# A change to a kernel

A Trainium2 kernel in raw Bass. Each change is traced through the code before it is run; then its result is given, and at the end why.

## The inputs

From the reference program:

~~~python
D_MODEL = 1024
BATCH = 1
SEQ = 512
DEPTH = 1
HEAD_DIM = 64
MOBA_HEADS = 8
MOBA_WIDTH = MOBA_HEADS * HEAD_DIM
MOBA_BLOCK = 256
MOBA_TOPK = 3
MOBA_Q_BLOCK = 64
ALIBI_MAX = 8.0
GLA_HEADS = 4
GLA_DK = 64
GLA_DV = 128
GLA_KEY_WIDTH = GLA_HEADS * GLA_DK
GLA_VAL_WIDTH = GLA_HEADS * GLA_DV
GLA_GATE_RANK = 16
GLA_GATE_TAU = 16.0
GLA_CHUNK = 64
MIX_WIDTH = MOBA_WIDTH + GLA_VAL_WIDTH
PROJ_WIDTH = 3 * MOBA_WIDTH + 2 * GLA_KEY_WIDTH + 2 * GLA_VAL_WIDTH + GLA_GATE_RANK
N_EXPERTS = 32
TOP_K = 4
D_EXPERT = D_MODEL
SWIGLU_ALPHA = 1.702
SWIGLU_LIMIT = 7.0
MOE_ROW_BLOCK = 128
PLE_DIM = 256
EPS = 1e-6
kernel_name = 'hybrid_moba_gla_moe_ple'
_drawn_inputs = setup_inputs
def setup_inputs(seed: int = 0) -> dict:
    key = jax.random.key(seed)
    ks = jax.random.split(key, 19)
    L = DEPTH
    def nrm(k, shape, scale):
        return jax.random.normal(k, shape, jnp.float32) * scale
    return {
        'x': nrm(ks[0], (BATCH, SEQ, D_MODEL), 1.0),
        'p': nrm(ks[1], (DEPTH, BATCH, SEQ, PLE_DIM), 1.0),
        'g_mix': 1.0 + nrm(ks[2], (L, D_MODEL), 0.01),
        'w_in': nrm(ks[3], (L, D_MODEL, PROJ_WIDTH), D_MODEL ** -0.5),
        'w_gla_gate': nrm(ks[4], (L, GLA_GATE_RANK, GLA_KEY_WIDTH), GLA_GATE_RANK ** -0.5),
        'b_gla_gate': nrm(ks[5], (L, GLA_KEY_WIDTH), 0.1),
        'g_gla_norm': 1.0 + nrm(ks[6], (L, GLA_DV), 0.01),
        'w_out': nrm(ks[7], (L, MIX_WIDTH, D_MODEL), MIX_WIDTH ** -0.5),
        'g_ffn': 1.0 + nrm(ks[8], (L, D_MODEL), 0.01),
        'w_router': nrm(ks[9], (L, D_MODEL, N_EXPERTS), D_MODEL ** -0.5),
        'b_router': nrm(ks[10], (L, N_EXPERTS), 0.01),
        'w1': nrm(ks[11], (L, N_EXPERTS, D_MODEL, 2 * D_EXPERT), D_MODEL ** -0.5),
        'b1': nrm(ks[12], (L, N_EXPERTS, 2 * D_EXPERT), 0.01),
        'w2': nrm(ks[13], (L, N_EXPERTS, D_EXPERT, D_MODEL), D_EXPERT ** -0.5),
        'b2': nrm(ks[14], (L, N_EXPERTS, D_MODEL), 0.01),
        'w_ple_gate': nrm(ks[15], (L, D_MODEL, D_MODEL), D_MODEL ** -0.5),
        'w_ple_proj': nrm(ks[16], (L, PLE_DIM, D_MODEL), PLE_DIM ** -0.5),
        'g_ple': 1.0 + nrm(ks[17], (L, D_MODEL), 0.01),
        'g_final': 1.0 + nrm(ks[18], (D_MODEL,), 0.01),
    }
def setup_inputs(seed=0):
    import zlib
    import numpy as np
    out = dict(_drawn_inputs(seed))
    spreads = {}
    factors = {'g_gla_norm': 12.562,
     'b1': 25.215,
     'b2': 96.544,
     'g_ple': 200.0,
     'g_final': 199.029,
     'g_mix': 2.981,
     'g_ffn': 11.529,
     'b_router': 13.264}
    for name, (base, spread) in spreads.items():
        noise = np.random.default_rng([zlib.crc32(name.encode()), seed]).standard_normal(out[name].shape)
        drawn = base * np.exp(spread * noise) if base else spread * noise
        out[name] = __import__('jax').numpy.asarray(drawn.astype(out[name].dtype))
    for name, factor in factors.items():
        out[name] = (out[name] * factor).astype(out[name].dtype)
    return out
~~~

## The kernel

This version passes the check below. Parts that the changes do not touch are left out, as marked.

~~~python
from contextlib import ExitStack
import concourse.bass as bass
from concourse import mybir
F32 = mybir.dt.float32
I32 = mybir.dt.int32
U32 = mybir.dt.uint32
U8 = mybir.dt.uint8
F32R = mybir.dt.float32r
ALU = mybir.AluOpType
ACT = mybir.ActivationFunctionType
AX = mybir.AxisListType
P = 128
SEQ = 512
D = 1024
NT = SEQ // P
NC = D // P
HD = 64
MH = 8
# ... lines 19 to 24 left out
CAP = 96
# ... lines 26 to 31 left out
EPS = 1e-6
# ... lines 33 to 35 left out
HRING = 4
PLE = 256
# ... lines 38 to 41 left out
def hybrid_layer(nc, x, p, g_mix, w_in, w_gla_gate, b_gla_gate, g_gla_norm, w_out, g_ffn, w_router, b_router,
                 w1, b1, w2, b2, w_ple_gate, w_ple_proj, g_ple, g_final, out):
    ctx = ExitStack()
    with ctx:
        def sb(name, shape, dt=F32):
            return ctx.enter_context(nc.sbuf_tensor(name, shape, dt))
        def sem(name):
            return ctx.enter_context(nc.semaphore(name))
        f_rows = nc.dram_tensor("f_rows", (SEQ + CAP, D), F32, kind="Internal").ap()
        y_sums = nc.dram_tensor("y_sums", (NZ * CAP, D), F32, kind="Internal").ap()
        def scope(*shapes):
            with ExitStack() as held_here:
                return [held_here.enter_context(nc.sbuf_tensor(name, shape, dt)) for name, shape, dt in shapes]
        aTl, _, PWh, aTh = scope(("aTl", [P, NC, SEQ], F32R), ("skip0", [P, 24576 - NC * SEQ], F32),
                                 ("PWh", [P, NC, 512], F32R), ("aTh", [P, NC, SEQ], F32R))
        _, HL = scope(("skip3", [P, 8192], F32), ("HL", [P, HRING, 2, 2048], F32R))
        W = sb("W", [P, 24576])
        def in_w(at, *shape):
            n = 1
            for s in shape:
                n *= s
            v = W[:, at:at + n]
            return v.rearrange("p (a b) -> p a b", a=shape[0]) if len(shape) == 2 else v
# ... lines 65 to 85 left out
        ident = sb("ident", [P, P])
        before = sb("before", [P, P])
# ... lines 88 to 91 left out
        mhalf = sb("mhalf", [P, 8])
# ... lines 93 to 97 left out
        ss = sb("ss", [P, 8])
        rstd = sb("rstd", [P, 8])
# ... lines 100 to 129 left out
        dist, chunk_ok, wag, wgate, wr, AT, OMS, M, wst = scope(
            ("dist", [P, 1280], F32),
            ("chunk_ok", [P, GH, P], U8),
            ("wag", [P, NC, RANK], F32), ("wgate", [RANK, 256], F32), ("wr", [P, NC, NE], F32),
            ("AT", [P, 512], F32), ("OMS", [P, 512], F32), ("M", [P, 6656], F32),
            ("wst", [P, 2, NC, 512], F32))
        AT, OMS = AT[:], OMS[:]
        wide = OMS.rearrange("p (t e) -> p t e", t=NT)
# ... lines 138 to 147 stand in the diff
        keep = M[:, 128:640]
        agT = M[0:RANK, 2048:2560]
# ... lines 150 to 154 left out
        prod = M[:, 512:1024].rearrange("p (a e) -> p a e", e=NE)
        ohJ = M[:, 1024:2560].rearrange("p (a j) -> p a j", j=CAP)
# ... lines 157 to 163 stand in the diff
            ("T1", [CAP, 512], F32), ("T2", [CAP, 512], F32), ("SIG", [CAP, 512], F32),
# ... lines 165 to 189 stand in the diff
        x_in = [sem(f"x_in{t}") for t in range(NT)]
# ... lines 191 to 198 left out
        ple_ld = sem("ple_ld")
# ... lines 200 to 226 left out
        kt_ready = sem("kt_ready")
        gla_kq = sem("gla_kq")
        kv_done = sem("kv_done")
        st_ready = sem("st_ready")
# ... lines 231 to 250 left out
        wo_done = sem("wo_done")
        h_ready = sem("h_ready")
# ... lines 253 to 260 left out
        lg_out = sem("lg_out")
# ... lines 262 to 270 left out
        pt2_done = sem("pt2_done")
# ... lines 272 to 277 stand in the diff
        blocks_done = sem("blocks_done")
# ... lines 279 to 354 left out
        def load_chunk(sp, b, k, e, slot=None):
            if k in (4, 5, 10, 11):
                f = 512 + 256 * (k - 4) if k < 6 else 256 * (k - 10)
                src = w2[0, bass.ds(e, 1), f:f + 256, :]
            else:
                c, n = 256 * (k % 6), 1024 * (k // 6)
                src = w1[0, bass.ds(e, 1), c:c + 256, n:n + 1024]
            slot = k % WRING if slot is None else slot
            sp.dma_start(w_slot(slot).rearrange("p (c n) -> p c n", c=2),
                         src.rearrange("o (c p) n -> p (o c) n", p=P)).then_inc(w_in_s[slot], 16)
# ... lines 365 to 377 left out
        def _(sp):
            for t in range(NT):
                sp.dma_start(H[:, t], x[0, t * P:(t + 1) * P, :]).then_inc(x_in[t], 16)
            for i in range(6):
                if i >= 1:
                    sp.wait_ge(p_lo, 4 * i)
                sp.dma_start(wst[:, 0], w_in_v[:, :, CH[i][1]:CH[i][1] + 512]).then_inc(wst_in[0], 16)
            sp.wait_ge(zero_ready, 1)
            sp.dma_start(y_sums.rearrange("(i r) n -> r i n", r=CAP), zero.unsqueeze(1).to_broadcast([CAP, NZ, D])).then_inc(y_zeroed, 16)
            sp.dma_start(f_rows[SEQ:, :], zero).then_inc(y_zeroed, 16)
            wo_v = w_out[0].rearrange("(c p) n -> p c n", p=P)
# ... lines 389 to 394 stand in the diff
                        sp.dma_start(H[:, t], x[0, t * P:(t + 1) * P, :]).then_inc(x_back, 16)
# ... lines 396 to 409 stand in the diff
            for r in range(4):
                sp.dma_start(b1raw[r * NE:(r + 1) * NE, :], b1[0, :, r * 512:(r + 1) * 512]).then_inc(bias_in, 16)
            sp.dma_start(b2s, b2[0]).then_inc(b2_in, 16)
# ... lines 413 to 419 stand in the diff
            sp.dma_start(gple, g_ple[0].partition_broadcast(P)).then_inc(gple_in, 16)
# ... lines 421 to 441 left out
            sp.dma_start(gfin, g_final.partition_broadcast(P)).then_inc(gfin_in, 16)
# ... lines 443 to 448 left out
        def _(pool):
            made = [0]
            def link(ins):
                made[0] += 1
                ins.then_inc(pool_step, 1)
                pool.wait_ge(pool_step, made[0])
# ... lines 455 to 467 left out
            for t in range(NT):
                pool.wait_ge(x_rstd, t + 1)
                pool.tensor_tensor(rstd[:, t:t + 1], ss[:, t:t + 1], mhalf[:, 0:1], ALU.pow).then_inc(rstd_ready, 1)
# ... lines 471 to 497 left out
            def go_rstd(t):
                pool.wait_ge(go_ss, t + 1)
                pool.tensor_tensor(rsg[:], ssg[:], mhalf[:, 0:GH], ALU.pow).then_inc(go_rs, 1)
            def h_rstd(t):
                pool.wait_ge(h_ms, t + 1)
# ... lines 503 to 508 stand in the diff
            def gather(b):
                if b > 0:
                    pool.wait_ge(xt_done, b)
                pool.indirect_dma_start(XG[:], None, f_rows, bass.IndirectOffsetOnAxis(ap=row_of[:, b:b + 1].bitcast(U32), axis=0)).then_inc(xg_in, 16)
            pool.wait_ge(row_ready, 2)
            pool.wait_ge(f_stored, 16 * NT)
# ... lines 515 to 527 stand in the diff
            def add_block(b):
# ... lines 529 to 532 left out
            def scale_ple(i):
                t, w = i // GPARTS, D // GPARTS
# ... lines 535 to 541 stand in the diff
                    pool.wait_ge(tab_ready, 1)
                gather(b + 2)
# ... lines 544 to 552 left out
            pool.tensor_tensor(held[:], tok[0:1, 0:1], tok[0:1, 0:1], ALU.add).then_inc(blocks_done, 1)
            pool.wait_ge(blocks_done, 1)
            pool.iota(tok_row, [[1, SEQ]], base=0, channel_multiplier=0, allow_small_or_imprecise_dtypes=True).then_inc(tok_row_ready, 1)
            for t in range(NT):
                pool.wait_ge(h3_ms, t + 1)
                pool.tensor_tensor(rstd[:, 6:7], ss[:, 6:7], mhalf[:, 0:1], ALU.pow).then_inc(h3_rs, 1)
        @block.scalar
        def _(act):
# ... lines 561 to 564 left out
            for t in range(NT):
                act.wait_ge(x_in[t], 16)
                act.activation(xs[:, t], H[:, t], ACT.Square, accum_out=ss[:, t:t + 1]).then_inc(ms_ready, 1)
            act.wait_ge(small_in, 64)
            act.activation(wagh[:], wag[:], ACT.Copy).then_inc(wag_hi, 1)
            act.wait_ge(turned_out, 1)
            for g in range(NC):
                act.wait_ge(proj, g + 1)
                act.activation(aTh[:, g], ps[:, g], ACT.Copy, scale=vc[:, g:g + 1]).then_inc(proj_out, 1)
            def upper(i):
                act.wait_ge(wst_in[0], 16 * (i + 1))
                for k in range(4):
# ... lines 577 to 582 left out
                    act.activation(PWh[:, 2 * k:2 * k + 2], wst[:, 0, 2 * k:2 * k + 2], ACT.Copy).then_inc(p_hi, 1)
# ... lines 584 to 604 left out
            act.activation(eG, G, ACT.Exp, scale=1.0 / TAU).then_inc(eg_ready, 1)
            act.activation(tmpG, G, ACT.Exp, scale=-1.0 / TAU).then_inc(eg_neg, 1)
# ... lines 607 to 611 left out
            act.activation(ktail, ktail, ACT.Exp, scale=1.0 / TAU).then_inc(dg_exp, 1)
# ... lines 613 to 620 left out
            for hp in range(2):
                act.wait_ge(proj, GRP["ktok"] + hp + 1)
                act.activation(ktok[:, :, hp * P:(hp + 1) * P], ps[:, (GRP["ktok"] + hp) % 4].rearrange("p (t f) -> p t f", t=NT),
                               ACT.Copy).then_inc(proj_out, 1)
# ... lines 625 to 628 left out
            for t in range(NT):
# ... lines 630 to 635 left out
                act.activation(rg[:, t], ps[:, g % 4], ACT.Copy).then_inc(sig_r, 1)
                act.activation(tmpG[:, 0], ps[:, g % 4], ACT.Sigmoid).then_inc(proj_out, 1)
            def expo(u):
                act.wait_ge(m_ready, u + 1)
                n = (u // MH + 1) * P
                act.activation(Pm[:, u % 4, 0:n], Pm[:, u % 4, 0:n], ACT.Exp, bias=nmax[:, u:u + 1],
                               accum_out=rsum[:, u:u + 1]).then_inc(p_exp, 1)
            def pt_copy(u):
                act.wait_ge(pt_done, u + 1)
                if u >= 2:
# ... lines 646 to 651 stand in the diff
                    act.wait_ge(y_zeroed, 32)
                else:
                    act.wait_ge(f_stored, 16 * t)
                act.activation(F, H[:, t], ACT.Square, accum_out=ss[:, 4:5]).then_inc(h_ss, 1)
# ... lines 656 to 658 left out
            for t in range(NT):
                for j in range(MH // 2 + 1):
# ... lines 661 to 669 stand in the diff
                            act.wait_ge(tg_done, t)
                        act.activation(ON, ps[:, 1], ACT.Square).then_inc(go_sq, 1)
                    if t >= 1 and j == MH // 2 - 1:
                        h_square(t - 1)
                act.wait_ge(tg_done, t + 1)
                act.activation(actT[:, 4:8, t * P:(t + 1) * P], ps[:, 2].rearrange("p (c q) -> p c q", c=4), ACT.Copy,
                               scale=vc[:, 18:19]).then_inc(tg_out, 1)
                act.wait_ge(pv_done, (t + 1) * MH)
                act.activation(actT[:, 0:4, t * P:(t + 1) * P], ps[:, 0].rearrange("p (c q) -> p c q", c=4), ACT.Copy).then_inc(tm_out, 1)
                if t >= 1:
                    store_f(t - 1)
            def split_hi(b, k, tail_k=None):
                if tail_k is not None:
                    act.wait_ge(w_in_s[k - 4], b * 32 + 16)
                    act.wait_ge(piece_used, b * NK + (k - 9))
                    act.activation(HL[:, k % HRING, 0], w_slot(k - 4), ACT.Copy).then_inc(w_hi, 1)
# ... lines 686 to 689 left out
                act.activation(HL[:, k % HRING, 0], w_slot(k), ACT.Copy).then_inc(w_hi, 1)
            for k in range(4):
# ... lines 692 to 714 stand in the diff
                               ACT.Copy).then_inc(hth_out, 1)
            def sigmoid(b, h):
                act.wait_ge(glu_min, b * 2 + (h + 1))
                act.activation(SIG[:], T1[:], ACT.Sigmoid, scale=ALPHA).then_inc(sig_done, 1)
            def split_x(b):
# ... lines 720 to 722 left out
                act.activation(halves(XTh[:]), ps[:, 6:8, 0:4 * CAP], ACT.Copy).then_inc(xh_ready, 1)
            def choose_bias(b):
# ... lines 725 to 728 left out
                act.activation(sel[:], pair[:, bass.ds(b, 1)].to_broadcast([P, CAP]), ACT.Copy).then_inc(sel_ready, 1)
            def store_y(b, used, second=False):
                act.wait_ge(gcol_ready, b + 1)
                act.activation(gcol[:], slot_gate[:, bass.ds(b, 1)], ACT.Copy).then_inc(gcol_ready, 1)
# ... lines 733 to 736 left out
                for i in range(2):
                    act.activation(YR[:, i * 512:(i + 1) * 512], ps[0:CAP, 4 + i], ACT.Copy, scale=gcol[:]).then_inc(yr_out, 1)
            def expert_block(b, second=False):
# ... lines 740 to 754 left out
                split_hi(b, 10)
# ... lines 756 to 771 stand in the diff
            split_hi(0, 9)
            act.wait_ge(slot_gates, 1)
            act.activation(slot_gate[:], ps[0:CAP, 5, 0:NBLK + NEXTRA], ACT.Copy).then_inc(slot_gates_out, 1)
            act.wait_ge(gt_done, 1)
            act.activation(GT, ps[CAP:P, 4], ACT.Copy).then_inc(gt_out, 1)
# ... lines 777 to 790 left out
            def gate_hi(g):
                act.wait_ge(w_in_s[2 + g], (n + NE) * 32 + (16 if g < 2 else 0))
                act.wait_ge(piece_used, (n + NE) * NK + (g - 3))
                act.activation(HL[:, (2 + g) % HRING, 0], w_slot(2 + g), ACT.Copy).then_inc(w_hi, 1)
# ... lines 795 to 798 left out
            for i in range(2):
                act.activation(YR[:, i * 512:(i + 1) * 512], ps[0:CAP, 4 + i], ACT.Copy).then_inc(last_out, 1)
            gate_hi(3)
            def tail_norm(t):
                for i, (lo, hi) in enumerate(tail_parts(t)):
# ... lines 804 to 806 left out
                    act.activation(OUTB[:, t % 2, lo:hi], H[:, t, lo:hi], ACT.Square, accum_out=sst[:, t + i:t + i + 1]).then_inc(h3_ss, 1)
            def h2_turned(t):
                for i in range(2):
# ... lines 810 to 812 left out
                    act.activation(h2Th[:, t % 2, 4 * i:4 * i + 4], ps[:, 6 + i].rearrange("p (c q) -> p c q", c=4), ACT.Copy).then_inc(h2h_out, 1)
# ... lines 814 to 827 left out
        def _(pe):
# ... lines 829 to 855 left out
            for i, (name, _) in enumerate(CH):
                if name == "v":
                    pe.wait_ge(kt_ready, 2)
# ... lines 859 to 865 left out
                    for c in range(7):
                        t, r = c // 2, GC * (c % 2)
                        bank, at = 4 + c % 2 + 2 * (t // 2), 256 * (t % 2)
# ... lines 869 to 874 left out
                for j in range(4):
                    g = GRP[name] + j
                    pe.wait_ge(proj_out, g - 3)
                    for c in range(NC):
# ... lines 879 to 886 left out
                        for m, (l, r) in enumerate(pairs):
                            last = pe.matmul(ps[:, g % 4], l, r, start=(c == 0 and m == 0), stop=(c == NC - 1 and m == 2))
                        if j == 3 and c in (1, 3, 5):
                            last.then_inc(p_used, 1)
# ... lines 891 to 898 stand in the diff
                    if last_tile:
                        pe.wait_ge(s_masked, NT * MH)
                    elif 2 * t + n >= 1:
                        pe.wait_ge(h_ready, 2 * t + n)
                if c == 0:
                    pe.wait_ge(tm_out, t + 1)
                last = pe.matmul(ps[:, bank], actT[:, c, t * P:(t + 1) * P], wst[:, n, c], start=(c == first_c), stop=(c == last_c))
# ... lines 906 to 912 stand in the diff
                    pe.wait_ge(on_ready, min(t + 2, NT))
                for c in range(4):
                    last = pe.transpose(ps[:, TURN_BANK[i], c * P:(c + 1) * P], H[:, t, (4 * i + c) * P:(4 * i + c + 1) * P], ident[:])
                last.then_inc(ft_done, 1)
            def router(t):
                pe.wait_ge(ft_out, 2 * t + 2)
                pe.wait_ge(wr_ready, 1)
                for c in range(NC):
                    last = pe.matmul(ps[:, 2, 0:NE], actT[:, c, t * P:(t + 1) * P], wr[:, c], start=(c == 0), stop=(c == NC - 1))
                last.then_inc(lg_done, 1)
# ... lines 923 to 928 stand in the diff
                if t >= 1:
# ... lines 930 to 935 left out
                for j in range(MH // 2 + 2):
                    if j < MH // 2:
# ... lines 938 to 940 left out
                        else:
                            pe.wait_ge(st_ready, 14)
# ... lines 943 to 946 left out
                    if j >= 2:
                        p0 = j - 2
                        pe.wait_ge(pt_out, t * MH + 2 * p0 + 2)
                        if t >= 1 and p0 == 0:
                            pe.wait_ge(tm_out, t)
                        for k in range(t + 1):
                            for i in range(2):
# ... lines 954 to 956 left out
                                if k == t:
# ... lines 958 to 963 stand in the diff
                    if 1 <= j <= MH // 2:
                        for u in (t * MH + 2 * j - 2, t * MH + 2 * j - 1):
# ... lines 966 to 968 left out
                            for k in range(t + 1):
                                last = pe.transpose(ps[:, 6 + u % 2, k * P:(k + 1) * P], Pm[:, u % 4, k * P:(k + 1) * P], ident[:])
                            last.then_inc(pt_done, 1)
                    if j == 1:
# ... lines 973 to 979 left out
                                             start=False, stop=True)
# ... lines 981 to 986 stand in the diff
                            pe.wait_ge(lg_out, t - 1)
                        for c in range(4):
                            last = pe.transpose(ps[:, 2, c * P:(c + 1) * P], ON[:, c * P:(c + 1) * P], ident[:])
                        last.then_inc(tg_done, 1)
                        if t >= 1:
                            turn_h(t - 1, 1)
                if t >= 1:
                    turn_h(t - 1, 0)
            A = NT * TOPK
# ... lines 996 to 1026 stand in the diff
            pe.wait_ge(mk_ready, 2)
            pe.matmul(ps[:, 6, 0:NE], ones[:], PX[:, T3], start=True, stop=False)
            pe.matmul(ps[:, 6, 0:NE], before[:], Mk[:, T3], start=False, stop=True).then_inc(rank_done, 1)
            pe.wait_ge(mk_ready, 3)
            pe.matmul(ps[:, 7, T3 * NE:NT * NE], ones[:], PX[:, NT], start=True, stop=True).then_inc(rank_done, 1)
# ... lines 1032 to 1056 stand in the diff
                pe.wait_ge(gd_ready, 1)
                for t in range(NT):
                    last = pe.transpose(ps[:, 4, t * P:(t + 1) * P], wide[:, t], ident[:])
                last.then_inc(gt_done, 1)
            def turn_x(b):
                pe.wait_ge(xg_in, b * 16 + 16)
                for c in range(NC):
                    last = pe.transpose(ps[:, 6 + c // 4, (c % 4) * CAP:(c % 4 + 1) * CAP], XG[:, c * P:(c + 1) * P], ident[0:CAP, 0:CAP])
# ... lines 1065 to 1111 left out
            def expert_block(b):
# ... lines 1113 to 1125 left out
                w1_chunk(b, 9)
                w2_chunk(b, 0, 0, 10, chunks(b, 10))
# ... lines 1128 to 1140 stand in the diff
                w1_chunk(0, 6)
                turn_hidden(0, 0)
                w1_chunk(0, 7)
                w1_chunk(0, 9)
                w2_chunk(0, 0, 0, 10, chunks(0, 10))
# ... lines 1146 to 1153 stand in the diff
            with pe.Fori(0, n + (NE - 1)) as i:
                expert_block(i + 1)
# ... lines 1156 to 1199 left out
        def _(dve):
            made = [0]
            def link(ins):
                made[0] += 1
                ins.then_inc(dve_step, 1)
                dve.wait_ge(dve_step, made[0])
# ... lines 1206 to 1231 left out
            dve.tensor_reduce(pair[:, 0:NE], ident[:].rearrange("p (j e) -> p e j", e=NE), AX.X, ALU.add).then_inc(pair_ready, 1)
            dve.memset(PX[:, 0], 0.0).then_inc(pair_ready, 1)
            dve.wait_ge(small_in, 64)
            dve.tensor_tensor(wr[:], wr[:], vc[:, 8:16].unsqueeze(2).to_broadcast([P, NC, NE]), ALU.mult).then_inc(wr_ready, 1)
# ... lines 1236 to 1240 left out
            for hp in range(2):
                dve.tensor_tensor_scan(G[:, hp], keep, G[:, hp], 0.0, ALU.mult, ALU.add).then_inc(g_ready, 1)
# ... lines 1243 to 1250 left out
            for h in range(GH):
                lo = 64 * (h % 2)
                dve.tensor_tensor(qz[lo:lo + 64, h], qraw[lo:lo + 64, h // 2], eG[lo:lo + 64, h // 2], ALU.mult).then_inc(gla_kq, 1)
            dve.wait_ge(eg_neg, 1)
            for hp in range(2):
                dve.tensor_tensor(kd[:, hp], kraw[:, hp], tmpG[:, hp], ALU.mult).then_inc(gla_kq, 1)
            rest(2)
            dve.wait_ge(dg_exp, 1)
            for hp in range(2):
                dve.tensor_tensor(ktail[:, hp], ktail[:, hp], kraw[:, hp], ALU.mult).then_inc(kt_ready, 1)
# ... lines 1261 to 1264 left out
            for c in range(7):
                bank, at = 4 + c % 2 + 2 * (c // 4), 256 * ((c // 2) % 2)
                if c >= 1:
                    dve.wait_ge(st_ready, 2 * c)
                for hp in range(2):
                    dve.scalar_tensor_tensor(out=st[:, c + 1, hp], in0=st[:, c, hp], scalar=eG[:, hp, c * GC + GC - 1:c * GC + GC],
                                             in1=ps[:, bank, at + hp * P:at + (hp + 1) * P], op0=ALU.mult, op1=ALU.add).then_inc(st_ready, 1)
            rest(5)
            for t in range(NT):
# ... lines 1274 to 1281 stand in the diff
            def ffn_mean(t):
                dve.wait_ge(h_ss, t + 1)
                mean(4, ss[:, 4:5]).then_inc(h_ms, 1)
            def ffn_rows(t):
# ... lines 1286 to 1288 left out
                dve.scalar_tensor_tensor(out=F, in0=H[:, t], scalar=rstd[:, 4:5], in1=gffn, op0=ALU.mult, op1=ALU.mult).then_inc(f_ready, 1)
            def half_turned(t, i, count):
                dve.wait_ge(ft_done, count)
                dve.tensor_copy(actT[:, 4 * i:4 * i + 4, t * P:(t + 1) * P], ps[:, TURN_BANK[i]].rearrange("p (c q) -> p c q", c=4)).then_inc(ft_out, 1)
            def logits(t):
                dve.wait_ge(lg_done, t + 1)
                dve.scalar_tensor_tensor(out=L[:, t], in0=ps[:, 2, 0:NE], scalar=rstd[:, 4:5], in1=b_all[:], op0=ALU.mult,
                                         op1=ALU.add).then_inc(lg_out, 1)
                dve.wait_ge(lg_out, t + 1)
# ... lines 1298 to 1302 left out
            def scale_pair(u):
                n = (u // MH + 1) * P
                dve.wait_ge(p_exp, u + 2)
                link(dve.reciprocal(rinv[:, u:u + 2], rsum[:, u:u + 2]))
                for i in (u, u + 1):
                    dve.tensor_scalar(Pm[:, i % 4, 0:n], Pm[:, i % 4, 0:n], rinv[:, i:i + 1], None, ALU.mult).then_inc(p_scaled, 1)
            dve.wait_ge(consts, 17)
            for t in range(NT):
                n = (t + 1) * P
# ... lines 1312 to 1317 stand in the diff
                    dve.wait_ge(s_done, u + 1)
                    if u >= 4:
                        dve.wait_ge(pt_done, u - 3)
                    dve.scalar_tensor_tensor(out=Pm[:, u % 4, 0:n], in0=dist[:, dbase[t]:dbase[t] + n], scalar=slope[h],
                                             in1=ps[:, 4 + h % 2, 0:n], op0=ALU.mult, op1=ALU.add).then_inc(s_masked, 1)
# ... lines 1323 to 1330 left out
                    if h == 4:
                        dve.wait_ge(go_sq, t + 1)
                        link(dve.tensor_reduce(ssg[:], ON.rearrange("p (h v) -> p h v", h=GH), AX.X, ALU.add))
                        dve.tensor_scalar(ssg[:], ssg[:], 1.0 / P, EPS, ALU.mult, ALU.add).then_inc(go_ss, 1)
                    if h == 5:
# ... lines 1336 to 1339 left out
                        dve.tensor_tensor(ON, ON, rg[:, t], ALU.mult).then_inc(on_ready, 1)
# ... lines 1341 to 1347 left out
            def rest_x(b):
                dve.wait_ge(xh_ready, b + 1)
                dve.tensor_tensor(halves(XTl[:]), ps[:, 6:8, 0:4 * CAP], halves(XTh[:]).bitcast(F32), ALU.subtract).then_inc(xl_ready, 1)
            def split_lo(b, k, ready=None):
                dve.wait_ge(w_hi, chunks(b, k) if ready is None else ready)
                dve.tensor_tensor(HL[:, k % HRING, 1], w_slot(k if ready is None else k - 4), HL[:, k % HRING, 0].bitcast(F32), ALU.subtract).then_inc(w_lo, 1)
# ... lines 1354 to 1399 left out
            T3 = NT - 1
# ... lines 1401 to 1420 left out
            logits(T3 - 1)
            dve.wait_ge(pair_ready, 2)
            link(experts_of(0, T3))
            for t in range(T3):
                ins = dve.tensor_tensor(PX[:, t + 1], PX[:, t], Mk[:, t], ALU.add)
                if t < T3 - 1:
                    link(ins)
# ... lines 1428 to 1441 stand in the diff
            experts_of(T3, NT).then_inc(mk_ready, 1)
            dve.wait_ge(mk_ready, 2)
            dve.tensor_tensor(PX[:, NT], PX[:, T3], Mk[:, T3], ALU.add).then_inc(mk_ready, 1)
            token_rows(T3, NT)
            dve.wait_ge(rank_done, 2)
            link(dve.tensor_copy(Jm[:, T3], ps[:, 6, 0:NE]))
            ranks(T3, NT, Jm)
# ... lines 1449 to 1453 left out
            def rows_from(sums, dst):
                link(dve.tensor_scalar(none[:, 0:dst.shape[1]], sums, 0.0, tok[0:CAP, NT:NT + 1], ALU.is_equal, ALU.mult))
                return dve.scalar_tensor_tensor(out=dst, in0=sums, scalar=float(SEQ), in1=none[:, 0:dst.shape[1]], op0=ALU.add, op1=ALU.add)
            rows_from(ps[0:CAP, 0, 0:NE], row_of[:, 0:NE]).then_inc(row_ready, 2)
            dve.wait_ge(e_out, 1)
            link(dve.tensor_reduce(s4[:], ex4[:], AX.X, ALU.add))
            link(dve.reciprocal(s4[:], s4[:]))
            link(dve.tensor_tensor(gate[:], ex4[:], s4[:].unsqueeze(2).to_broadcast([P, NT, TOPK]), ALU.mult))
            link(dve.tensor_scalar(extra[:], cnt[:], CAP + 0.5, None, ALU.is_gt))
            for j in range(2, MAXFULL + 1):
# ... lines 1464 to 1469 stand in the diff
            rest_x(0)
            split_lo(0, 2)
            split_lo(0, 3)
            link(dve.tensor_tensor(xbase[:], xend[:], extra[:], ALU.subtract))
            link(dve.tensor_tensor(xbase[:], xbase[:], it_b[:, 0:NE], ALU.subtract))
            link(dve.tensor_scalar(xbase[:], xbase[:], float(NE - 1), None, ALU.add))
# ... lines 1476 to 1508 left out
            dve.tensor_reduce(Gd, prod.rearrange("p (t k) e -> p t e k", k=TOPK), AX.X, ALU.add).then_inc(gd_ready, 1)
# ... lines 1510 to 1610 left out
~~~

## The check

Each version is built for the chip and then run in the instruction-level simulator with its race detector on. The run must end, and the outputs must be finite and agree with the reference within bounds. A version can fail by a data race, a semaphore race, a deadlock, NaN or inf, wrong values, a read of memory that it has not written, or a refusal by the build. The simulator fills memory that was never written with NaN and refuses most reads of bytes that still belong to an earlier tile.

## Change 1, to the kernel above

~~~diff
--- before.py
+++ after.py
@@ -138,10 +138,10 @@
         Gd = wide[:, :, CAP:P]
         _, wagh, wagl, _, PWl = scope(("skip1", [P, 3712], F32), ("wagh", [P, NC, RANK], F32R), ("wagl", [P, NC, RANK], F32R),
                                       ("skip2", [P, 9856], F32), ("PWl", [P, NC, 512], F32R))
-        wpp = wst[:, 0, 0:4, :].rearrange("p a b -> p (a b)").rearrange("p (c n) -> p c n", c=2)
-        prow = wst[:, 0, 4:6, :].rearrange("p a b -> p (a b)").rearrange("p (t n) -> p t n", t=NT)
-        pT = wst[:, 0, 6:8, :]
-        pleo = wst[:, 1, :, :].rearrange("p a b -> p (a b)").rearrange("p (t n) -> p t n", t=NT)
+        wpp = in_w(18432, 2, D)
+        prow = in_w(20480, NT, PLE)
+        pT = in_w(21504, 2, SEQ)
+        pleo = in_w(0, NT, D)
         Pm = M[:, 0:2048].rearrange("p (b n) -> p b n", b=4)
         PTs = M[:, 2048:3072].rearrange("p (b n) -> p b n", b=2)
         vraw = M[0:19, 0:P]
@@ -157,7 +157,7 @@
         xcmp = M[:, 1024:1024 + NEXTRA * NE].rearrange("p (b e) -> p b e", b=NEXTRA)
         full, has, Jm = (M[:, a:a + NT * NE].rearrange("p (t e) -> p t e", t=NT) for a in (3424, 3552, 3680))
         oh_tok = M[:, 4640:5152].rearrange("p (a e) -> p a e", e=NE)
-        BB, _, HIDr, HIDTh, HIDTl, T1, T2, SIG, XG, XTh, XTl, W45, _, sel = scope(
+        BB, _, HIDr, HIDTh, HIDTl, T1, T2, SIG, XG, XTh, XTl, W45, W01, sel = scope(
             ("BB", [P, D], F32R), ("skip7", [P, 2048], F32),
             ("HIDr", [CAP, D], F32),
             ("HIDTh", [P, NC, CAP], F32R), ("HIDTl", [P, NC, CAP], F32R),
@@ -165,25 +165,25 @@
             ("XG", [CAP, D], F32),
             ("XTh", [P, NC, CAP], F32R), ("XTl", [P, NC, CAP], F32R),
             ("W45", [P, 2, 2048], F32),
-            ("skip5", [P, 4096], F32),
+            ("W01", [P, 2, 2048], F32),
             ("sel", [P, CAP], F32R))
         _, tables = scope(("skipR", [P, D], F32), ("tables", [P, NT * TOPK, NBLK + NEXTRA], F32))
         def w_slot(k):
             s = k % WRING
-            return W[:, s * 2048:(s + 1) * 2048] if s < 4 else W45[:, s - 4]
+            return W01[:, s] if s < 2 else W[:, s * 2048:(s + 1) * 2048] if s < 4 else W45[:, s - 4]
         def halves(ap):
             return ap.rearrange("p (a c) j -> p a (c j)", a=2)
         TL, = scope(("TL", [P, 9728], F32))
         _, h2Th, h2Tl = scope(("skip8", [P, 4096], F32), ("h2Th", [P, 2, NC, P], F32R), ("h2Tl", [P, 2, NC, P], F32R))
         SG = TL[:, 0:2048].rearrange("p (b n) -> p b n", b=2)
         OUTB = TL[:, 2048:4096].rearrange("p (b n) -> p b n", b=2)
-        gfin = W[:, 0:D]
+        gfin = W01[:, 0, 0:D]
         actf = actT[:].rearrange("p c n -> p (c n)")
         gple = actf[:, 0:D]
         _, acc3 = scope(("skip9", [P, XT_AT], F32), ("acc3", [P, D], F32))
         rows_b2 = actf[:, 3 * D:4 * D]
         slot_tok, GT = gst[0:CAP, :], gst[CAP:P, :]
-        tok_row = W[0:CAP, D:D + SEQ]
+        tok_row = W01[0:CAP, 0, D:D + SEQ]
         def acc(t):
             return actf[:, t * D:(t + 1) * D] if t < NT - 1 else acc3[:]
         ps = ctx.enter_context(nc.psum_tensor("ps", [P, 8, 512], F32))
@@ -272,6 +272,8 @@
         pt2_out = sem("pt2_out")
         pp_done = sem("pp_done")
         pp_ss = sem("pp_ss")
+        pp_ms = sem("pp_ms")
+        ple_normed = sem("ple_normed")
         pp_rs = sem("pp_rs")
         pp_out = sem("pp_out")
         ple_scaled = sem("ple_scaled")
@@ -389,6 +391,10 @@
             for n in range(2):
                 if n == 0:
                     sp.wait_ge(p_lo, 24)
+                    sp.wait_ge(st_ready, 14)
+                    sp.wait_ge(kt_ready, 2)
+                    sp.dma_start(wpp, w_ple_proj[0].rearrange("(c p) n -> p c n", p=P)).then_inc(ple_ld, 16)
+                    sp.dma_start(prow, p[0, 0].rearrange("(t p) n -> p t n", p=P)).then_inc(ple_ld, 16)
                 else:
                     sp.wait_ge(proj, NGRP)
                     for t in range(NT):
@@ -396,14 +402,12 @@
                     sp.wait_ge(rg_ready, NT)
                     sp.dma_start(gffn, g_ffn[0].partition_broadcast(P)).then_inc(gffn_in, 16)
                 sp.dma_start(wst[:, n], wo_v[:, :, n * 512:(n + 1) * 512]).then_inc(wst_in[n], 16)
-            for k in range(2):
-                load_chunk(sp, 0, k, 0)
             sp.wait_ge(s_done, NT * MH)
             for k in range(2, 4):
                 load_chunk(sp, 0, k, 0)
             sp.wait_ge(wo_done, 2 * NT - 1)
-            sp.dma_start(wpp, w_ple_proj[0].rearrange("(c p) n -> p c n", p=P)).then_inc(ple_ld, 16)
-            sp.dma_start(prow, p[0, 0].rearrange("(t p) n -> p t n", p=P)).then_inc(ple_ld, 16)
+            for k in range(2):
+                load_chunk(sp, 0, k, 0)
             sp.wait_ge(w_lo, 1)
             load_chunk(sp, 0, 6, 0)
             sp.wait_ge(lg_done, NT)
@@ -413,7 +417,6 @@
             for k in range(7, 10):
                 sp.wait_ge(w_lo, k - 5)
                 load_chunk(sp, 0, k, 0)
-            sp.wait_ge(pp_done, NT)
             for k in range(10, NK):
                 load_chunk(sp, 0, k, 0)
             sp.wait_ge(bb_ready, BB_PARTS)
@@ -503,6 +506,9 @@
                 pool.tensor_tensor(rstd[:, 4:5], ss[:, 4:5], mhalf[:, 0:1], ALU.pow).then_inc(h_rs, 1)
             for t in range(NT):
                 go_rstd(t)
+                if t == 2:
+                    pool.wait_ge(pp_ms, 1)
+                    pool.tensor_tensor(rstd[:, 0:NT], ss[:, 0:NT], mhalf[:, 0:NT], ALU.pow).then_inc(pp_rs, 1)
                 if t > 0:
                     h_rstd(t - 1)
             h_rstd(NT - 1)
@@ -515,13 +521,7 @@
             pool.wait_ge(y_zeroed, 32)
             gather(0)
             pool.tensor_tensor(asked[:], tok[0:1, 0:1], tok[0:1, 0:1], ALU.add).then_inc(x_asked, 1)
-            for t in range(NT):
-                pool.wait_ge(pp_ss, t + 1)
-                link(pool.tensor_scalar(ss[:, 5:6], ss[:, 7:8], 1.0 / D, EPS, ALU.mult, ALU.add))
-                pool.tensor_tensor(rstd[:, 5:6], ss[:, 5:6], mhalf[:, 0:1], ALU.pow).then_inc(pp_rs, 1)
-                pool.wait_ge(pp_rs, t + 1)
-                if t == 1:
-                    gather(1)
+            gather(1)
             def add_rows(rows):
                 pool.indirect_dma_start(y_sums, bass.IndirectOffsetOnAxis(ap=rows.bitcast(U32), axis=0), YR, None,
                                         compute_op=ALU.add).then_inc(y_added, 16)
@@ -535,7 +535,7 @@
                 n = slice((i % GPARTS) * w, (i % GPARTS + 1) * w)
                 if i == 0:
                     pool.wait_ge(gple_in, 16)
-                    pool.wait_ge(pp_out, NT)
+                    pool.wait_ge(ple_normed, NT)
                 pool.tensor_tensor(pleo[:, t, n], pleo[:, t, n], gple[:, n], ALU.mult).then_inc(ple_scaled, 1)
             for b in range(NE - 1):
                 if b + 2 == NE:
@@ -646,6 +646,21 @@
                     act.wait_ge(pv_done, u - 1)
                 n = (u // MH + 1) * P
                 act.activation(PTs[:, u % 2, 0:n], ps[:, 6 + u % 2, 0:n], ACT.Copy).then_inc(pt_out, 1)
+            def ple_out(j):
+                if j == 0:
+                    for c in range(2):
+                        act.wait_ge(pt2_done, c + 1)
+                        act.activation(pT[:, c], ps[:, 3 - c], ACT.Copy).then_inc(pt2_out, 1)
+                else:
+                    for i in (2 * j - 2, 2 * j - 1):
+                        act.wait_ge(pp_done, i + 1)
+                        act.activation(pleo[:, i // 2, (i % 2) * 512:(i % 2 + 1) * 512], ps[:, 3 - i % 2], ACT.Copy).then_inc(pp_out, 1)
+            def ple_square(t):
+                act.wait_ge(pp_out, 2 * NT)
+                act.activation(wpp[:, t % 2], pleo[:, t], ACT.Square, accum_out=ss[:, t:t + 1]).then_inc(pp_ss, 1)
+            def ple_scale(t):
+                act.wait_ge(pp_rs, 1)
+                act.activation(pleo[:, t], pleo[:, t], ACT.Copy, scale=rstd[:, t:t + 1]).then_inc(ple_normed, 1)
             def h_square(t):
                 act.wait_ge(h_ready, 2 * t + 2)
                 if t == 0:
@@ -661,9 +676,15 @@
                     for i in (2 * j, 2 * j + 1):
                         if j < MH // 2:
                             expo(t * MH + i)
+                    if t == 0:
+                        ple_out(j)
                     for i in (2 * j - 2, 2 * j - 1):
                         if j >= 1:
                             pt_copy(t * MH + i)
+                    if t == 1 and j < NT:
+                        ple_square(j)
+                    if t == 2 and j < NT:
+                        ple_scale(j)
                     if j == 1:
                         act.wait_ge(go_done, t + 1)
                         if t >= 1:
@@ -692,23 +713,11 @@
                 split_hi(0, k)
             h_square(NT - 1)
             store_f(NT - 1)
-            for c in range(2):
-                act.wait_ge(pt2_done, c + 1)
-                act.activation(pT[:, c], ps[:, 4 + c], ACT.Copy).then_inc(pt2_out, 1)
             act.wait_ge(e_in, 1)
             act.activation(ex4[:], ex4[:], ACT.Exp).then_inc(e_out, 1)
             act.activation(gcol[:], tok[0:CAP, 0:1], ACT.Sigmoid).then_inc(gcol_ready, 1)
             act.wait_ge(bias_in, 64)
             act.activation(BB[:, 0:512], b1raw, ACT.Copy).then_inc(bb_hi, 1)
-            def ple_rows(t):
-                a = 2 + 2 * (t % 2)
-                return ps[:, a:a + 2].rearrange("p a n -> p (a n)")
-            def ple_square(t):
-                act.wait_ge(pp_done, t + 1)
-                act.activation(pleo[:, t], ple_rows(t), ACT.Square, accum_out=ss[:, 7:8]).then_inc(pp_ss, 1)
-            def ple_scale(t):
-                act.wait_ge(pp_rs, t + 1)
-                act.activation(pleo[:, t], ple_rows(t), ACT.Copy, scale=rstd[:, 5:6]).then_inc(pp_out, 1)
             def move_out(b, h):
                 act.wait_ge(th_done, b * 2 + (h + 1))
                 act.activation(HIDTh[:, 4 * h:4 * h + 4], ps[:, 2 * h, 0:4 * CAP].rearrange("p (f j) -> p f j", f=4),
@@ -756,16 +765,8 @@
                 move_out(b, 0)
                 split_hi(b, 11)
             split_x(0)
-            ple_square(0)
             choose_bias(0)
-            ple_scale(0)
-            ple_square(1)
             split_hi(0, 8)
-            ple_scale(1)
-            ple_square(2)
-            ple_scale(2)
-            ple_square(3)
-            ple_scale(3)
             split_hi(0, 6)
             split_hi(0, 7)
             sigmoid(0, 0)
@@ -891,8 +892,8 @@
                     last.then_inc(proj, 1)
             def mix_out(t, n, c):
                 last_tile = t == NT - 1
-                first_c, last_c = (4, 3) if last_tile and n == 0 else (0, NC - 1)
-                bank = 5 - n if last_tile else 3
+                first_c, last_c = (4, 3) if last_tile and n == 1 else (0, NC - 1)
+                bank = 4 + n if last_tile else 3
                 if c == first_c:
                     pe.wait_ge(wst_in[n], (112, 16)[n])
                     pe.wait_ge(tg_out, t + 1)
@@ -906,7 +907,7 @@
                 if c == last_c:
                     last.then_inc(wo_done, 1)
             def turn_h(t, i):
-                pe.wait_ge(h_ready, 2 * t + i + 1)
+                pe.wait_ge(h_ready, 2 * t + (i if t < NT - 1 else 1 - i) + 1)
                 if i == 0:
                     pe.wait_ge(tg_out, min(t + 2, NT))
                 else:
@@ -923,6 +924,22 @@
             pe.wait_ge(proj_out, NGRP)
             pe.wait_ge(gla_kq, 6)
             pe.wait_ge(consts, 17)
+            def turn_ple():
+                pe.wait_ge(ple_ld, 32)
+                for c in range(2):
+                    for t in range(NT):
+                        last = pe.transpose(ps[:, 3 - c, t * P:(t + 1) * P], prow[:, t, c * P:(c + 1) * P], ident[:])
+                    last.then_inc(pt2_done, 1)
+            def ple_half(i):
+                if i == 0:
+                    pe.wait_ge(pt2_out, 2)
+                elif i >= 2:
+                    pe.wait_ge(pp_out, i - 1)
+                t, n = i // 2, i % 2
+                for c in range(2):
+                    last = pe.matmul(ps[:, 3 - i % 2], pT[:, c, t * P:(t + 1) * P], wpp[:, c, n * 512:(n + 1) * 512],
+                                     start=(c == 0), stop=(c == 1))
+                last.then_inc(pp_done, 1)
             MIX_STEPS = [range(0, 5), range(5, 8), range(8, 13), range(13, 16)] + 2 * [range(0)]
             for t in range(NT):
                 tt = slice(t * P, (t + 1) * P)
@@ -958,6 +975,11 @@
                                     last.then_inc(pv_done, 1)
                     if t >= 2 and j == 0:
                         router(t - 2)
+                    if t == 0 and j == 0:
+                        turn_ple()
+                    elif t == 0 and j <= MH // 2:
+                        ple_half(2 * j - 2)
+                        ple_half(2 * j - 1)
                     if t >= 1:
                         for c in MIX_STEPS[j]:
                             mix_out(t - 1, c // NC, c % NC)
@@ -981,6 +1003,8 @@
                         last.then_inc(go_done, 1)
                     if j == MH // 2:
                         pe.wait_ge(on_ready, t + 1)
+                        if t == 0:
+                            pe.wait_ge(pp_out, 2 * NT)
                         if t >= 1:
                             pe.wait_ge(tg_out, t)
                         if t >= 2:
@@ -996,31 +1020,27 @@
             A3 = A - TOPK
             T3 = NT - 1
             for c in (4, 5):
-                mix_out(T3, 0, c)
+                mix_out(T3, 1, c)
             router(T3 - 1)
             for c in (6, 7, 0, 1, 2, 3):
-                mix_out(T3, 0, c)
+                mix_out(T3, 1, c)
             pe.wait_ge(mk_ready, 1)
             pe.matmul(ps[:, 7, 0:T3 * NE], ones[:], PX[:, 0:T3], start=True, stop=False)
             pe.matmul(ps[:, 7, 0:T3 * NE], before[:], Mk[:, 0:T3], start=False, stop=True).then_inc(rank_done, 1)
             for c in range(NC):
                 if c == 5:
                     pe.wait_ge(lg_out, T3)
-                    turn_h(T3, 0)
-                mix_out(T3, 1, c)
+                    turn_h(T3, 1)
+                mix_out(T3, 0, c)
             def slot_tokens(a0, a1):
                 for a in range(a0, a1):
                     last = pe.matmul(ps[0:CAP, 0, 0:NE], ohJ[:, a, :], oh_tok[:, a, :], start=(a == 0), stop=(a == A - 1))
                 if a1 == A:
                     last.then_inc(tok_done, 1)
-            def turn_ple(c):
-                for t in range(NT):
-                    last = pe.transpose(ps[:, 4 + c, t * P:(t + 1) * P], prow[:, t, c * P:(c + 1) * P], ident[:])
-                last.then_inc(pt2_done, 1)
             pe.wait_ge(oh_ready, 1)
             pe.wait_ge(ft_out, 2 * T3 + 1)
             slot_tokens(0, 2)
-            turn_h(T3, 1)
+            turn_h(T3, 0)
             slot_tokens(2, 3)
             router(T3)
             slot_tokens(3, 8)
@@ -1032,25 +1052,8 @@
             slot_tokens(8, A3)
             pe.wait_ge(oh_ready, 2)
             slot_tokens(A3, A)
-            pe.wait_ge(ple_ld, 32)
-            for c in range(2):
-                turn_ple(c)
-            def ple_tile(t, parts=(0, 1)):
-                a = 2 + 2 * (t % 2)
-                if t >= 2:
-                    pe.wait_ge(pp_out, t - 1)
-                for n in parts:
-                    for c in range(2):
-                        last = pe.matmul(ps[:, a + n], pT[:, c, t * P:(t + 1) * P], wpp[:, c, n * 512:(n + 1) * 512],
-                                         start=(c == 0), stop=(c == 1))
-                if parts[-1] == 1:
-                    last.then_inc(pp_done, 1)
-            pe.wait_ge(pt2_out, 2)
-            pe.wait_ge(lg_out, NT)
-            ple_tile(0, (0,))
             def gate_tables():
                 pe.wait_ge(gate_oh, 1)
-                pe.wait_ge(pp_out, NT)
                 for a in range(A):
                     last = pe.matmul(ps[0:CAP, 5, 0:NBLK + NEXTRA], ohJ[:, a, :], tables[:, a, :], start=(a == 0), stop=(a == A - 1))
                 last.then_inc(slot_gates, 1)
@@ -1128,13 +1131,10 @@
                 w2_chunk(b, 0, 1, 11, chunks(b, 11))
             def first_expert():
                 w1_chunk(0, 0)
-                ple_tile(2)
                 w1_chunk(0, 1)
-                ple_tile(3)
                 w1_chunk(0, 2)
                 turn_x(1)
                 w1_chunk(0, 3)
-                pe.wait_ge(pp_out, NT - 1)
                 add_b1(0)
                 w1_chunk(0, 8)
                 gate_tables()
@@ -1146,8 +1146,6 @@
                 w2_chunk(0, 0, 1, 11, chunks(0, 11))
             pe.wait_ge(row_ready, 2)
             turn_x(0)
-            ple_tile(0, (1,))
-            ple_tile(1)
             first_expert()
             pe.wait_ge(tab_ready, 1)
             n = extra_count(pe)
@@ -1274,8 +1272,8 @@
                 dve.wait_ge(proj_out, GRP["r"] + t + 1)
                 dve.wait_ge(sig_r, t + 1)
                 dve.tensor_tensor(rg[:, t], rg[:, t], tmpG[:, 0], ALU.mult).then_inc(rg_ready, 1)
-            def add_mix(t, n, bank=3):
-                dve.wait_ge(wo_done, 2 * t + n + 1)
+            def add_mix(t, n, bank=3, count=None):
+                dve.wait_ge(wo_done, 2 * t + n + 1 if count is None else count)
                 if t == 0:
                     dve.wait_ge(x_back, 16 * NT)
                 dve.tensor_tensor(H[:, t, n * 512:(n + 1) * 512], H[:, t, n * 512:(n + 1) * 512], ps[:, bank], ALU.add).then_inc(h_ready, 1)
@@ -1312,6 +1310,9 @@
                 dve.wait_ge(a_done, t + 1)
                 if t >= 1:
                     dve.wait_ge(go_done, t)
+                if t == 2:
+                    dve.wait_ge(pp_ss, NT)
+                    dve.tensor_scalar(ss[:, 0:NT], ss[:, 0:NT], 1.0 / D, EPS, ALU.mult, ALU.add).then_inc(pp_ms, 1)
                 dve.copy_predicated(AT, chunk_ok[:].rearrange("p h q -> p (h q)"), ps[:, 1]).then_inc(a_out, 1)
                 for h in range(MH):
                     u = t * MH + h
@@ -1428,14 +1429,13 @@
                 else:
                     ins.then_inc(mk_ready, 1)
             token_rows(0, T3)
-            add_mix(T3, 0, 5)
+            add_mix(T3, 1, 5, 2 * T3 + 1)
             dve.wait_ge(rank_done, 1)
             link(dve.tensor_copy(Jm[:, 0:T3], ps[:, 7, 0:T3 * NE].rearrange("p (t e) -> p t e", t=T3)))
             ranks(0, T3, Jm)
-            split_lo(0, 0)
-            half_turned(T3, 0, 2 * T3 + 1)
-            add_mix(T3, 1, 4)
-            half_turned(T3, 1, 2 * T3 + 2)
+            half_turned(T3, 1, 2 * T3 + 1)
+            add_mix(T3, 0, 4, 2 * T3 + 2)
+            half_turned(T3, 0, 2 * T3 + 2)
             ffn_mean(T3)
             ffn_rows(T3)
             logits(T3)
@@ -1464,6 +1464,7 @@
                 link(dve.scalar_tensor_tensor(out=extra[:], in0=cnt[:], scalar=j * CAP + 0.5, in1=extra[:], op0=ALU.is_gt, op1=ALU.add))
             link(dve.tensor_tensor_scan(xend[:], ones[:, 0:NE], extra[:], 0.0, ALU.mult, ALU.add))
             dve.wait_ge(x_asked, 1)
+            split_lo(0, 0)
             split_lo(0, 1)
             dve.wait_ge(bb_hi, 1)
             dve.tensor_tensor(BB[:, 512:D], b1raw, BB[:, 0:512].bitcast(F32), ALU.subtract).then_inc(bb_ready, 1)
~~~

### Trace

1. Hunks in order.
   - `wpp`, `prow`, `pT`, `pleo` move from `wst` to `W` at words 18432, 20480, 21504 and 0.
   - `skip5` becomes `W01`. Slots 0 and 1 of `w_slot`, `gfin` and `tok_row` follow it.
   - New semaphores `pp_ms` and `ple_normed`.
   - SP: the `wpp`/`prow` loads move early, behind `p_lo`, `st_ready` 14 and `kt_ready` 2. Chunks 0 and 1 move behind `wo_done` 7. The `pp_done` wait goes.
   - Pool: the four PLE powers become one `pow` over `rstd[:, 0:NT]` at `t == 2`. `scale_ple` waits `ple_normed`.
   - ACT: `ple_out` at t=0, `ple_square` at t=1, `ple_scale` at t=2. The late versions go.
   - PE: `turn_ple` and `ple_half` at t=0 on banks 2 and 3. The last tile mixes n=1 first, with `turn_h` swapped.
   - DVE: `pp_ms` at t=2, swapped `add_mix`/`half_turned`, and `split_lo(0, 0)` after `x_asked`.

2. Addresses. The scope helper releases its tensors, so the later scopes overlay one base. In the "dist" scope the words run: dist 0-1280, chunk_ok 128 more, wag 128, wgate 256, wr 256, AT 512, OMS 512, M 3072-9728, `wst` 9728-17920. In the "BB" scope `W45` falls at 9728-13824 and `W01` at 13824-17920. So `W45` is `wst[:, 0]` and `W01` is `wst[:, 1]`. `W01` replaces a skip of equal size, so no space is added. `HL` starts at word 8192 of `W`; `wpp` is `HL[:, 2, 1]`, and `prow` and `pT` lie in `HL[:, 3, 0]`.

3. Can chunks 0 and 1 overwrite live `w_out` in `wst[:, 1]`? Tiles 0 to 2 give `wo_done` 6, and the last tile now finishes n=1 first, giving 7. SP's `sp.wait_ge(wo_done, 2 * NT - 1)` therefore covers the last read of `wst[:, 1]`. The n=0 half is still read until 8, but it holds chunks 10 and 11, loaded after `sp.wait_ge(lg_done, NT)`. That router follows `ft_out` 8, hence both additions to H. Closed.

4. Does the swap stay consistent? n=1 uses bank `4 + n` = 5 and `add_mix(T3, 1, 5, 2 * T3 + 1)` waits 7. n=0 uses bank 4 with count 8. `turn_h(T3, 1)` waits `h_ready` 6 + (1-1) + 1 = 7, and `turn_h(T3, 0)` waits 8. They match.

5. Can the early load of `wpp`/`prow` hit live GLA data at 18432-21504? The `in_w` layout is left out, so this cannot be settled; the waits on `st_ready` 14 and `kt_ready` 2 cover the state recurrence and `ktail`. `pleo` at W[0:4096] is `aTl`'s place. Its first write follows `pp_done`, which PE raises after all projections, and follows `expo(0)`, whose `m_ready` DVE raises after the `rg` loop. No fault shows in the printed lines.

6. PLE at t=0. PE j=0 transposes into bank 3 then bank 2 and raises `pt2_done` 1, 2. ACT j=0 copies both after `expo(0)` and `expo(1)`. PE j=1 runs halves 0 (bank 3) and 1 (bank 2) after `pt2_out` 2. Half 2 waits `pp_out` 1, and half 7 waits 6. ACT `ple_out(1)` at j=1 waits `pp_done` 1 and 2, which PE raises before its transposes of u=0,1. At j=4 halves 6 and 7 come before PE waits `pp_out` 8, and ACT `ple_out(4)` precedes `pt_copy`. No cycle here. Bank 2 is reused for ON only after `pp_out` 8, and bank 3 at t=1 later still. Closed.

7. `ple_square(0..3)` run at t=1, j=0..3. `pp_out` 8 is already reached, so they cannot block. Scratch `wpp` is finished with, because all `pp_done` increments precede the last `pp_out`. `pp_ss` reaches 4 within t=1. At the head of DVE's t=2, `dve.wait_ge(pp_ss, NT)` is then met and `pp_ms` becomes 1.

8. Pool at t=2: does `pp_rs` arrive when ACT wants it? Pool's order is `go_rstd(0)`, `go_rstd(1)`, `h_rstd(0)`, then `go_rstd(2)`, and only after that `pool.wait_ge(pp_ms, 1)` and the `pow` with `.then_inc(pp_rs, 1)`. `go_rstd(2)` begins with `pool.wait_ge(go_ss, t + 1)`, so it needs `go_ss` >= 3. `pp_rs` is thus held behind `go_ss` 3 on Pool's own queue.

9. Who raises `go_ss` to 3? DVE, once per tile: `if h == 4:` then `dve.wait_ge(go_sq, t + 1)`, the reduction, and `.then_inc(go_ss, 1)`. The third one is in tile t=2 and needs `go_sq` >= 3.

10. Who raises `go_sq` to 3? ACT in tile t=2, at `act.activation(ON, ps[:, 1], ACT.Square).then_inc(go_sq, 1)`, under `if j == 1:`. Before it in ACT's stream stand, at t=2:
   - j=0: `expo(16)`, `expo(17)`, no `pt_copy`, then `if t == 2 and j < NT: ple_scale(j)`, that is `ple_scale(0)`.
   - j=1: `expo(18)`, `expo(19)`, two `pt_copy` calls, `ple_scale(1)`, and only then the Square.
   `ple_scale(0)` opens with `act.wait_ge(pp_rs, 1)`.

11. Is there another way out? `pp_rs` has one increment left, the `pow` after `go_rstd(2)`; the diff deletes the old loop. `go_ss` is 2 after tiles 0 and 1. The one printed increment of `go_sq` gives 2 by then. Waits on one engine's stream are met in program order; the Trainium skill (the PSUM page) calls the ScalarE, VectorE and GpSimdE queues strict FIFO. The ring is:
   - ACT at `ple_scale(0)` waits `pp_rs` 1 from Pool.
   - Pool in `go_rstd(2)` waits `go_ss` 3 from DVE.
   - DVE at t=2, h=4 waits `go_sq` 3 from ACT, or stalls sooner on an input that ACT has yet to produce.
   - ACT's `go_sq` 3 lies after `ple_scale(0)`.
   The ring does not depend on timing.

12. Remaining places, briefly. `split_lo(0, 0)` now follows `x_asked`, so SP's `w_lo` 1 comes later. `x_asked` needs `row_ready`, `f_stored` and `y_zeroed`, none of which the printed lines tie to chunk 6. `ss` and `rstd` columns 0-3 are reused long after the input norm, and columns 4 and 6 stay separate. Neither place gives an earlier failure.

13. Weighing. The only open point before tile 2 is the unseen `W` layout, which is possible at most. The ring ACT, Pool, DVE in tile 2 is certain on every schedule: the power for PLE stands behind `go_rstd(2)`, while its consumer stands ahead of the Square that `go_rstd(2)` depends on. The forecast is that tiles 0 and 1 run, tile 2 stops with ACT at `pp_rs`, Pool at `go_ss` and DVE behind them, and the run ends as a deadlock.

Verdict before the run: it deadlocks (chance of passing: 3 in 100).

### Result

The version deadlocked.

~~~text
DeadlockException: Deadlock detected!
simulate(): machine quiescent with 18 timeline(s) still parked — deadlock:
  core 0 I-1368: parked on SemWait { wait: SyncWait { sync_type: semaphore, id: 196, ant_name: Some("pp_rs"), wait_mode: sem_ge_imm, wait_value: Some(1), wait_reg: None }, receive_overhead_ns: 8 }
  core 0 I-2850: parked on SemWait { wait: SyncWait { sync_type: semaphore, id: 159, ant_name: Some("pt_out"), wait_mode: sem_ge_imm, wait_value: Some(18), wait_reg: None }, receive_overhead_ns: 12 }
  core 0 I-4283: parked on SemWait { wait: SyncWait { sync_type: semaphore, id: 163, ant_name: Some("go_sq"), wait_mode: sem_ge_imm, wait_value: Some(3), wait_reg: None }, receive_overhead_ns: 7 }
  core 0 I-456: parked on SemWait { wait: SyncWait { sync_type: semaphore, id: 164, ant_name: Some("go_ss"), wait_mode: sem_ge_imm, wait_value: Some(3), wait_reg: None }, receive_overhead_ns: 35 }
[cut]
~~~

## Trying a fix

Steps 8 to 11 found this fault. The printed part of the cut message shows it: `pp_rs` 1 is ACT in `ple_scale(0)`, `go_ss` 3 Pool in `go_rstd(2)`, `go_sq` 3 DVE, and `pt_out` 18 PE. The power must precede `go_rstd(2)`.

~~~diff
--- before.py
+++ after.py
@@ -506,8 +506,8 @@
                 pool.tensor_tensor(rstd[:, 4:5], ss[:, 4:5], mhalf[:, 0:1], ALU.pow).then_inc(h_rs, 1)
             for t in range(NT):
-                go_rstd(t)
                 if t == 2:
                     pool.wait_ge(pp_ms, 1)
                     pool.tensor_tensor(rstd[:, 0:NT], ss[:, 0:NT], mhalf[:, 0:NT], ALU.pow).then_inc(pp_rs, 1)
+                go_rstd(t)
                 if t > 0:
                     h_rstd(t - 1)
~~~

DVE raises `pp_ms` at the head of tile 2, before it needs `go_sq` 3, and its `pp_ss` 4 comes from ACT's tile 1. Pool can then raise `pp_rs` first, which frees ACT to reach the Square. No count changes. The left-out `W` layout and the later chunk schedule, which the deadlock hid, remain the risk, so a pass is likely but not certain. Chance of passing: 77 in 100.

The patched version failed with a data race.

~~~text
RaceCondition: Single-core race (core 0)
WRITE(actT) without proper synchronization with prior op READ(actT) which is PE instruction #1083, but this WRITE is only synchronized with PE instructions through #1082.
Prior Instruction I-3152 :  PE Matmult out=[dt.float32@ps_set+2048:[[4096, 128], [1, 512]]] in=[dt.float32@wst_set+2560:[[8192, 128], [1, 512]], dt.float32@actT_set+2944:[[4096, 128], [1, 128]]] start_tensor_calc=False stop_tensor_calc=False tile_size=(128, 128) tile_position=(0, 0) 
Current Instruction I-4458 : DVE TensorCopy wait:S[ft_done]>=7 out=[dt.float32@actT_set+2432:[[4096, 128], [512, 4], [1, 128]]] in=[dt.float32@ps_set+512:[[4096, 128], [1, 512]]]  update:S[ft_out]++1
~~~

### A second try, on top of the first

The first fault is gone: the run passes the ring in tile 2, and a fault that it hid now shows. The DVE copy that waits `ft_done` 7 reads bank 1 and writes `actT` from word 2432, which is 4*512+384: `half_turned(T3, 1, 2 * T3 + 1)`, chunks 4 to 7 of tile 3. The PE read is at `actT` word 2944 = 5*512+384 with `wst` word 2560, so it is `mix_out(T3, 0, 5)`. The change made `turn_h(T3, 1)` go first, at `c == 5`, so chunks 5, 6 and 7 are still multiplied after the transposes that raise `ft_done` 7. Previously that place turned half 0, whose chunks 0 to 3 were finished. A repair can read chunks 4 to 7 before `turn_h(T3, 1)`: order 4 to 7, 0, turn, 1 to 3, with matching start and stop flags. This keeps the overlap and the new order of the halves.

~~~diff
--- before.py
+++ after.py
@@ -893,5 +893,5 @@
             def mix_out(t, n, c):
                 last_tile = t == NT - 1
-                first_c, last_c = (4, 3) if last_tile and n == 1 else (0, NC - 1)
+                first_c, last_c = (4, 3) if last_tile else (0, NC - 1)
                 bank = 4 + n if last_tile else 3
                 if c == first_c:
@@ -1028,6 +1028,6 @@
             pe.matmul(ps[:, 7, 0:T3 * NE], ones[:], PX[:, 0:T3], start=True, stop=False)
             pe.matmul(ps[:, 7, 0:T3 * NE], before[:], Mk[:, 0:T3], start=False, stop=True).then_inc(rank_done, 1)
-            for c in range(NC):
-                if c == 5:
+            for c in (4, 5, 6, 7, 0, 1, 2, 3):
+                if c == 1:
                     pe.wait_ge(lg_out, T3)
                     turn_h(T3, 1)
~~~

Five matmuls still precede the turn, now including every read of chunks 4 to 7, so `ft_done` 7 covers them. The write of chunks 0 to 3 waits `ft_done` 8, after both mixes. Start falls on chunk 4 and stop on chunk 3, and `wo_done` still reaches 8. The order of the sum changes only by rounding. The left-out `TURN_BANK` is likely bank 2 for half 0; a clash there with the slot sums, or a later hidden race, is the remaining risk. Chance of passing: 76 in 100.

The patched version passed the check.

The run confirms both repairs together under the simulator and its race detector, on one schedule; it was not run on a chip. The first try had already shown that the ring was gone. The patch cures both faults and adds no wait: the turn still follows five matmuls. It gives up the ascending channel order of that sum. The bank of half 0 was a guess at the left-out `TURN_BANK`, and no printed line settles it.

## Why change 1 failed

The rule comes from the code: an increment must not stand behind a wait that depends on work its consumer's engine does later. Before the change the PLE powers stood after Pool's per-tile loop, and ACT asked for them after its own.

The second rule is also the code's: a turned half may overwrite its channel groups in `actT` only after their last read. Here the wait for `ft_done` gives that order only if the read stands ahead of the transposes that raise the count. The wait for `ft_done` covers PE work up to that increment and nothing behind it. Before the change the first half turned was 0, and its groups had been read by then.

A chip would likely hang in the first version too (not run): the waits are in the program, and the Trainium skill's page on debugging hangs lists unsatisfiable semaphore waits as a cause.

The trace in hindsight. Steps 8 to 11 decided the deadlock and hold. Recounted and matching: the scope sums 9728, 13824 and 17920, `wpp` at 18432 as `HL[:, 2, 1]`, `wo_done` 7 and 8, and `pp_out` 8. Step 11 left open whether DVE would stall sooner; it stalled at `go_sq`.

The trace missed the second fault. Step 4 matched the banks and the counts of the swap and stopped there. It did not ask which channel groups of `actT` the copy behind `turn_h(T3, 1)` overwrites, nor which of them PE had still to read. The fault lies behind the ring of tile 2, so the forecast of the first failure in step 13 holds.

Step 5 rested on the left-out `in_w` layout and on an unprinted `m_ready` increment. Step 3 took the slots of chunks 10 and 11 from an unprinted `WRING`, and step 12 on `x_asked` rested partly on left-out lines. The patched version keeps those placements and waits and passes, so no simulator failure lies there.

To carry over. When a new engine-to-engine handoff is put into an existing per-tile loop, list what stands ahead of its increment on the producer and what stands behind its wait on the consumer, and check that the first does not need the second, in the same tile or a later one. When two halves of a step are swapped, match the counts and also check which bytes each half overwrites and whether their last read stands ahead of the increment waited for.
